# A change to a kernel

A Trainium2 kernel in raw Bass. Each change is traced through the code before it is run; then its result is given, and at the end why.

## The inputs

From the reference program:

~~~python
D_MODEL = 1024
BATCH = 1
SEQ = 256
DEPTH = 2
DEC_BATCH = 1
DEC_SEQ = 256
PAST_LEN = 128
CHUNK = 128
A_GROUPS = 8
A_WIDTH = D_MODEL
A_GROUP_DIM = A_WIDTH // A_GROUPS
B_HEADS = 8
B_HEAD_DIM = D_MODEL // (2 * B_HEADS)
B_WIDTH = B_HEADS * 2 * B_HEAD_DIM
Q_BLOCK = 128
ATTN_SCALE = B_HEAD_DIM ** -0.5
N_BUCKETS = 32
MAX_DIST = 128
D_FF = 2816
CONV_W = 3
EPS = 1e-6
SPLITS = (A_WIDTH, 2 * A_WIDTH, 2 * A_WIDTH + B_WIDTH, 2 * A_WIDTH + 2 * B_WIDTH,
          2 * A_WIDTH + 3 * B_WIDTH, 2 * A_WIDTH + 3 * B_WIDTH + D_MODEL)
IN_COLS = 2 * A_WIDTH + 3 * B_WIDTH + 2 * D_MODEL
kernel_name = "hybrid_sgu_diffattn_encoder"
_drawn_inputs = setup_inputs
def setup_inputs(seed: int = 0) -> dict:
    key = jax.random.key(seed)
    ks = jax.random.split(key, 20)
    f32 = jnp.float32
    nrm = lambda k, shape, scale: jax.random.normal(k, shape, f32) * scale
    return {
        "x_prompt": nrm(ks[0], (BATCH, SEQ, D_MODEL), 1.0),
        "x_sample": nrm(ks[1], (DEC_BATCH, DEC_SEQ, D_MODEL), 1.0),
        "rel_bias": nrm(ks[2], (N_BUCKETS, B_HEADS), 0.5),
        "g_mix": 1.0 + nrm(ks[3], (DEPTH, D_MODEL), 0.02),
        "w_in": nrm(ks[4], (DEPTH, D_MODEL, IN_COLS), D_MODEL ** -0.5),
        "sgu_g": 1.0 + nrm(ks[5], (DEPTH, A_WIDTH), 0.02),
        "sgu_w": nrm(ks[6], (DEPTH, A_GROUPS, CHUNK, CHUNK), 0.5 * CHUNK ** -0.5),
        "sgu_b": 1.0 + nrm(ks[7], (DEPTH, A_GROUPS, CHUNK), 0.1),
        "lam_qk": nrm(ks[8], (DEPTH, 4, B_HEAD_DIM), 0.1),
        "sub_g": 1.0 + nrm(ks[9], (DEPTH, 2 * B_HEAD_DIM), 0.02),
        "w_br": nrm(ks[10], (DEPTH, 2, A_WIDTH, D_MODEL), A_WIDTH ** -0.5),
        "w_out": nrm(ks[11], (DEPTH, D_MODEL, D_MODEL), D_MODEL ** -0.5),
        "g_ffn": 1.0 + nrm(ks[12], (DEPTH, D_MODEL), 0.02),
        "w_up": nrm(ks[13], (DEPTH, D_MODEL, 2 * D_FF), D_MODEL ** -0.5),
        "conv_w": nrm(ks[14], (DEPTH, CONV_W, 2 * D_FF), CONV_W ** -0.5),
        "conv_b": nrm(ks[15], (DEPTH, 2 * D_FF), 0.02),
        "w_down": nrm(ks[16], (DEPTH, D_FF, D_MODEL), D_FF ** -0.5),
        "g_final": 1.0 + nrm(ks[17], (D_MODEL,), 0.02),
    }
def setup_inputs(seed=0):
    import zlib
    import numpy as np
    out = dict(_drawn_inputs(seed))
    spreads = {}
    factors = {'sgu_g': 8.0, 'sub_g': 5.281, 'g_ffn': 3.088, 'conv_b': 2.908, 'g_final': 2.869}
    for name, (base, spread) in spreads.items():
        noise = np.random.default_rng([zlib.crc32(name.encode()), seed]).standard_normal(out[name].shape)
        drawn = base * np.exp(spread * noise) if base else spread * noise
        out[name] = __import__('jax').numpy.asarray(drawn.astype(out[name].dtype))
    for name, factor in factors.items():
        out[name] = (out[name] * factor).astype(out[name].dtype)
    return out
~~~

## The kernel

This version passes the check below. Parts that the changes do not touch are left out, as marked.

~~~python
import math
import numpy as np
import concourse.bass as bass
from concourse import mybir
F32 = mybir.dt.float32
F32R = mybir.dt.float32r
ALU = mybir.AluOpType
ACT = mybir.ActivationFunctionType
AX = mybir.AxisListType
LN_EXP = "natural_log_exp_and_others"
P = 128
D_MODEL = 1024
KT = D_MODEL // P
SEQ = 256
REQS = 2
N = REQS * SEQ
TOK = N // P
DEPTH = 2
HEADS = 8
GROUPS = 8
D_FF = 2816
FT = D_FF // P
CONV_W = 3
EPS = 1e-6
N_BUCKETS = 32
MAX_DIST = 128
ATTN_SCALE = 64 ** -0.5
CW = 256
PAIRS = D_MODEL // CW
# ... lines 30 to 38 left out
S_D = S_F + 2 * FSLOT
SLOTS = S_D + 3 * PAIRS
HALVES = 2 * SLOTS
EVACS = 2 * S_D + 2 * PAIRS
UNITS = 4 * HEADS
assert SLOTS % 2 == 0
def kd(s):
    s %= SLOTS
    return KD_BESIDE if 4 <= s < S_M1 else KD_FIRST if s < 4 else KD_REST
# ... lines 48 to 51 left out
C_FIRST = C_FFN + KT
C_SUB = C_FIRST + KT
C_ONE = C_SUB + 1
C_LAM = C_ONE + 1
C_SUBS = C_LAM + 1
NPAR = C_SUBS + 1
ROWS2 = C_ONE - P
def lam_init(layer):
    return 0.8 - 0.6 * math.exp(-0.3 * layer)
def bucket_onehot():
    f = np.float32
    half = N_BUCKETS // 2
# ... lines 64 to 70 left out
def encoder_kernel(nc, x_prompt, x_sample, rel_bias, g_mix, w_in, sgu_g, sgu_w, sgu_b, lam_qk, sub_g,
                   w_br, w_out, g_ffn, w_up, conv_w, conv_b, w_down, g_final, y_prompt, y_sample):
    onehot = nc.inline_tensor(bucket_onehot(), "bucket_onehot")
    x_spill = nc.dram_tensor("x_spill", [P, KT, N], F32, kind="Internal")
    bias_rows = nc.dram_tensor("bias_rows", [HEADS, 2 * SEQ], F32, kind="Internal")
# ... lines 76 to 79 left out
    raw = [sb(f"raw{i}", 8 * i, [P, 8, CW]) for i in range(2)]
    w_hi = [sb(f"w_hi{i}", 16 + 8 * i, [P, 8, CW], F32R) for i in range(2)]
    w_lo = [sb(f"w_lo{i}", 32 + 8 * i, [P, 8, CW], F32R) for i in range(2)]
    xg_hi = sb("xg_hi", 48, [P, KT, N], F32R)
    xg_lo = sb("xg_lo", 64, [P, KT, N], F32R)
# ... lines 85 to 91 left out
    par_all = small("par_all", [P, DEPTH, NPAR])
    par = small("par", [P, NPAR])
    ident = small("ident", [P, P])
# ... lines 95 to 105 left out
    lam_s = small("lam_s", [P, DEPTH, 2])
    lam_e = small("lam_e", [P, DEPTH, 2])
# ... lines 108 to 118 left out
    x_res = sb("x_res", 135, [P, KT, N])
# ... lines 120 to 148 left out
    par_rows = sb("par_rows", 151, [P, DEPTH, 2, P])
    lam_in = sb("lam_in", 153, [P, DEPTH, 4, 64])
    lam_pr = sb("lam_pr", 155, [P, DEPTH, 2, 64])
    buckets = sb("buckets", 157, [N_BUCKETS, 2 * SEQ - 1])
    table = sb("table", 159, [N_BUCKETS, HEADS])
    bias_v = sb("bias_v", 187, [HEADS, 2 * SEQ])
    gain_fin = sb("gain_fin", 199, [P, D_MODEL])
    y_tok = sb("y_tok", 151, [P, TOK, D_MODEL])
    bank = [nc.alloc_psum_tensor(f"bank{i}", [P, 512], F32) for i in range(8)]
    LOGIT, TRANS, HEAD = 4, 6, 7
    HEAD_SUM = LOGIT
    def f32(ap):
        return ap.bitcast(F32)
# ... lines 162 to 164 left out
    raw_in = [sem(f"raw_in{i}") for i in range(2)]
    hi_split = sem("hi_split")
    lo_vector = sem("lo_vector")
    lo_pool = sem("lo_pool")
    proj_done = sem("proj_done")
    evacuated = sem("evacuated")
    xg_hi_ok, xg_lo_ok = sem("xg_hi_ok"), sem("xg_lo_ok")
# ... lines 172 to 176 left out
    par_ok = sem("par_ok")
# ... lines 178 to 195 left out
    x_in = [sem(f"x_in{t}") for t in range(TOK)]
    x_kept = sem("x_kept")
    lam_in_ok, table_in, bias_out = sem("lam_in_ok"), sem("table_in"), sem("bias_out")
    par_in = [sem(f"par_in{i}") for i in range(DEPTH)]
    setup_t, setup_c, par_t = sem("setup_t"), sem("setup_c"), sem("par_t")
    lam_pr_ok, lam_s_ok, lam_e_ok, lam_ok = sem("lam_pr_ok"), sem("lam_s_ok"), sem("lam_e_ok"), sem("lam_ok")
    gain_in, y_t, y_tok_ok, y_out = sem("gain_in"), sem("y_t"), sem("y_tok_ok"), sem("y_out")
    y_ok = [sem(f"y_ok{i}") for i in range(2)]
    Y_ORDER = range(TOK)
# ... lines 205 to 222 stand in the diff
    def _(sp):
        for t in range(TOK):
            src = (x_prompt, x_sample)[t // 2]
            sp.dma_start(x_tok[:, t, :], src[0, (t % 2) * P:(t % 2 + 1) * P, :]).then_inc(x_in[t], 16)
        for l in range(DEPTH):
            def load(s, src, off=0, n=8):
                sp.wait_ge(lo_vector, l * SLOTS + off + (s + 1))
                sp.wait_ge(lo_pool, l * SLOTS + off + (s + 1))
                sp.dma_start(raw[s % 2][:, 0:n, :], src).then_inc(raw_in[s % 2], 16)
            def block_of(w, col, kt=(0, 8)):
                v = w[bass.ds(l, 1)].rearrange("a (t p) c -> p (a t) c", p=P)
                return v[:, kt[0]:kt[0] + kt[1], bass.ds(col, CW)]
            br = w_br.rearrange("l b k c -> l (b k) c")
# ... lines 236 to 245 stand in the diff
                        sp.wait_ge(sguw_t, l * 2 + 2)
                        sp.wait_ge(bias_out, 16)
                        toeplitz = bass.AP(bias_rows, 0, [[1, P], [2 * SEQ, HEADS], [1, 3 * P]])
                        sp.dma_start(bias_t[:, :, :], toeplitz).then_inc(bias_in, 16)
            for j in range(0, PAIRS // 2):
                for n in range(2):
                    load(S_U + n, block_of(w_in, (2 * j + n) * CW + COL_U), off=2 * j)
            load(S_M1, block_of(w_in, COL_GB))
            load(S_M1 + 1, block_of(br, 0, (KT, KT)))
            gain_row = sgu_g[bass.ds(l, 1)].rearrange("a d -> (a d)").partition_broadcast(P)
            sbias_row = sgu_b[bass.ds(l, 1)].rearrange("a g t -> (a g t)").partition_broadcast(P)
            sp.wait_ge(qk_done, l * UNITS + UNITS)
            sp.dma_start(gain_b[:, :], gain_row)\
              .then_inc(sgu_in, 16)
            sp.dma_start(sbias_b[:, :, :].rearrange("p g t -> p (g t)"), sbias_row)\
# ... lines 261 to 267 left out
            sp.wait_ge(ya_lo_ok, l * 8 + 8)
            sp.dma_start(x_res[:, :, :], x_spill.ap()).then_inc(reloaded, 16)
# ... lines 270 to 279 left out
        sp.wait_ge(lo_vector, DEPTH * SLOTS + 1)
        sp.wait_ge(lo_pool, DEPTH * SLOTS + 1)
        sp.dma_start(raw[0][:, :, :], w_in[0, :, 0:CW].rearrange("(t p) c -> p t c", p=P)).then_inc(raw_in[0], 16)
        sp.wait_ge(g_lo_ok, DEPTH * FT)
        sp.dma_start(gain_fin[:, :], g_final.partition_broadcast(P)).then_inc(gain_in, 16)
        sp.wait_ge(spilled, 16 * DEPTH)
        for n, t in enumerate(Y_ORDER):
            sp.wait_ge(y_ok[n % 2], n // 2 + 1)
            y = (y_prompt, y_sample)[t // 2]
            sp.dma_start(y[0, (t % 2) * P:(t % 2 + 1) * P, :], y_tok[:, t, :]).then_inc(y_out, 16)
        sp.wait_ge(y_out, 16 * TOK)
    @block.gpsimd
    def _(pool):
        nc.gpsimd.memset(ident[:, :], 0.0).then_inc(ident_ok, 1)
# ... lines 294 to 296 left out
        nc.gpsimd.memset(junk[:, :], 0.0).then_inc(lo_pool, 2)
# ... lines 298 to 310 left out
        for l in range(DEPTH):
# ... lines 312 to 316 left out
            def k_parts(p, half):
                t, hi, lo = qk_f32[half], k_hi[(2 * p + half) % 3], k_lo[(2 * p + half) % 3]
                pool.wait_ge(qk_hi_ok, l * 16 + 4 * p + (half + 3))
                for m in range(2):
                    rows = slice(64 * m, 64 * m + 64)
# ... lines 322 to 356 left out
    def _(sc):
        def norm_operands(norm, m, ready, scale):
            sc.wait_ge(evacuated, ready)
            nc.scalar.activation(xg_hi[:, m, :], x_res[:, m, :], ACT.Identity, scale=scale).then_inc(xg_hi_ok, 1)
# ... lines 361 to 364 left out
            nc.scalar.activation(sq[m % 2][:, :], x_res[:, m, :], ACT.Square).then_inc(sq_ok, 1)
        def split_slot(l, s, off=0, n=8, free=True):
            sc.wait_ge(raw_in[s % 2], (l * SLOTS + off) * 8 + 16 * (s // 2 + 1))
            if free:
                sc.wait_ge(proj_done, proj_n(l, s - 2, 1, 2 * off))
            nc.scalar.activation(w_hi[s % 2][:, 0:kd(s), :], raw[s % 2][:, 0:kd(s), :], ACT.Copy).then_inc(hi_split, 1)
            nc.scalar.activation(w_hi[s % 2][:, kd(s):n, :], raw[s % 2][:, kd(s):n, :], ACT.Copy).then_inc(hi_split, 1)
        def norm_rms(norm):
            sc.wait_ge(ss_done, norm + 1)
            nc.scalar.activation(ln_buf[:, :], bank[HEAD][:, :], ACT.Ln, scale=1.0 / D_MODEL, bias=eps[:, :])\
# ... lines 375 to 416 stand in the diff
                split_slot(l, s, off, n, free)
            def qk_hi(p, o):
                h, t = 2 * p + o % 2, qk_f32[o % 2]
                sc.wait_ge(evacuated, evac_n(l, slot_evac(S_R + 4 * p + o // 2, o % 2)))
                if h >= 3:
                    sc.wait_ge(qk_done, l * UNITS + 4 * (h - 2))
                if (p, o) == (0, 3):
                    sc.wait_ge(spilled, l * 16 + 16)
                for m in range(2):
                    rows, other = slice(64 * m, 64 * m + 64), slice(64 - 64 * m, 128 - 64 * m)
                    dst = (q_st if o < 2 else k_hi)[h % 3]
                    last = nc.scalar.activation(dst[rows, m, :], t[rows, :], ACT.Copy)
                    if o >= 2:
                        last = nc.scalar.activation(dst[other, m, :], t[rows, :], ACT.Copy)
                last.then_inc(qk_hi_ok, 1)
            def exps(r, i):
                a = 8 * r + i
                sc.wait_ge(max_ok, l * UNITS + a + 1)
                for m in range(2):
                    nc.scalar.activation(logit[i % 2][:, m, :], logit[i % 2][:, m, :], ACT.Exp,
# ... lines 437 to 446 left out
            def head_out(h):
                if h:
                    sc.wait_ge(yb_lo_ok, l * HEADS + h)
                sc.wait_ge(pv_done, l * 16 + 2 * h + 2)
                nc.scalar.activation(head_o[:, :], bank[HEAD][:, :], ACT.Copy).then_inc(head_o_ok, 1)
                sc.wait_ge(head_o_ok, l * HEADS + h + 1)
                nc.scalar.activation(head_sq[:, :], head_o[:, :], ACT.Square).then_inc(head_sq_ok, 1)
            def head_norm(h):
                sc.wait_ge(head_ss, l * HEADS + h + 1)
                nc.scalar.activation(head_rms[:, :], bank[HEAD_SUM][:, :], ACT.Ln, scale=1.0 / P, bias=eps[:, :])\
                  .then_inc(head_ln_ok, 1)
                sc.wait_ge(head_ln_ok, l * HEADS + h + 1)
                nc.scalar.activation(head_rms[:, :], head_rms[:, :], ACT.Exp, scale=-0.5).then_inc(head_rms_ok, 1)
            def head_hi(h):
                sc.wait_ge(head_y_ok, l * HEADS + h + 1)
                nc.scalar.activation(yb_hi[:, h, :], head_o[:, :], ACT.Copy).then_inc(yb_hi_ok, 1)
            def va_squares(p, half):
                sc.wait_ge(evacuated, evac_n(l, slot_evac(S_R + 4 * p + 3, half)))
# ... lines 465 to 470 left out
            def attention_window(r, i):
# ... lines 472 to 484 left out
                    exps(r, i + 1)
                elif r + 1 < PAIRS:
                    exps(r + 1, 0)
                if i == 6:
                    head_out(2 * r)
            for i in range(8):
                if i % 2 == 0:
# ... lines 492 to 497 stand in the diff
                    for b in range(2):
                        sc.wait_ge(sguw_t, l * 2 + b + 1)
                        nc.scalar.activation(sgu_t[:, 4 * b:4 * b + 4, :],
                                             bank[LOGIT + b][:, :].rearrange("p (g t) -> p g t", g=4), ACT.Copy)\
                          .then_inc(sguw_ok, 1)
                if i == 7:
                    va_squares(0, 0)
# ... lines 505 to 525 left out
            def sigmoid(s, off, half):
                sc.wait_ge(evacuated, evac_n(l, slot_evac(s, half)) + 2 * off)
                nc.scalar.activation(gate[half][:, :], gate[half][:, :], ACT.Sigmoid).then_inc(gate_ok, 1)
            def gating_hi(j, half):
                sc.wait_ge(mix_y_ok, l * 8 + j * 2 + (half + 1))
                nc.scalar.activation(ya_hi[:, bass.ds(2 * j + half, 1), :].rearrange("p a n -> p (a n)"),
                                     mix[half][:, :], ACT.Copy).then_inc(ya_hi_ok, 1)
# ... lines 533 to 590 left out
            def gated_hi(i, half):
                sc.wait_ge(gated_ok, (l * FSLOT + i) * 2 + (half + 1))
                nc.scalar.activation(g_hi[:, bass.ds(2 * i + half, 1), :].rearrange("p a n -> p (a n)")
                                     if not isinstance(i, int) else g_hi[:, 2 * i + half, :],
                                     gated[half][:, :], ACT.Copy).then_inc(g_hi_ok, 1)
# ... lines 596 to 599 left out
            for j in range(PAIRS):
# ... lines 601 to 603 left out
                for half in range(2):
                    m = 2 * j + half
                    norm_operands(2 * l + 2, m, evac_n(l, down_evac(j, half)), par[:, C_NEXT + m:C_NEXT + m + 1])
        sc.wait_ge(ss_done, 2 * DEPTH + 1)
        nc.scalar.activation(ln_buf[:, 0:TOK], bank[HEAD][:, :].rearrange("p (t q) -> p t q", t=TOK)[:, :, 0], ACT.Ln,
                             scale=1.0 / D_MODEL, bias=eps[:, :]).then_inc(log_ok, 1)
        sc.wait_ge(log_ok, 2 * DEPTH + 1)
        nc.scalar.activation(rms_col[:, :], ln_buf[:, 0:TOK], ACT.Exp, scale=-0.5).then_inc(rms_ok, 1)
        sc.wait_ge(rms_ok, 2 * DEPTH + 1)
        sc.wait_ge(y_tok_ok, KT)
        for t in Y_ORDER[1::2]:
            nc.scalar.activation(y_tok[:, t, :], y_tok[:, t, :], ACT.Copy, scale=rms_col[:, t:t + 1]).then_inc(y_ok[1], 1)
    @block.vector
    def _(ve):
        nc.vector.memset(ones[:, :], 1.0).then_inc(consts, 1)
        nc.vector.memset(eps[:, :], EPS).then_inc(consts, 1)
# ... lines 620 to 628 stand in the diff
            ve.wait_ge(evacuated, ready)
            ve.wait_ge(xg_hi_ok, norm * KT + (m + 1))
# ... lines 631 to 685 stand in the diff
                nc.vector.tensor_tensor(w_lo[p_][:, 0:kd(s), :], raw[p_][:, 0:kd(s), :], f32(w_hi[p_][:, 0:kd(s), :]),
                                        ALU.subtract).then_inc(lo_vector, 1)
            def qk_lo(p, o):
                h, t = 2 * p + o % 2, qk_f32[o % 2]
                hi, lo = ((q_st, q_st) if o < 2 else (k_hi, k_lo))
                ve.wait_ge(qk_hi_ok, l * 16 + 4 * p + (o + 1))
                for m in range(2):
                    rows, other = slice(64 * m, 64 * m + 64), slice(64 - 64 * m, 128 - 64 * m)
                    last = nc.vector.tensor_tensor(lo[h % 3][other, m, :], t[rows, :], f32(hi[h % 3][rows, m, :]),
                                                   ALU.subtract)
                last.then_inc(qk_lo_vector, 1)
            def per_token(ap, t, n):
                return rms_col[:, t:t + 2].unsqueeze(2).to_broadcast([P, 2, n])
            def evac_round(p, n, half):
                s = S_R + 4 * p + n
                b = bank[2 * (s % 2) + half]
                ve.wait_ge(proj_done, proj_n(l, s, half))
                if n < 2:
# ... lines 704 to 709 left out
                    nc.vector.tensor_tensor(qk_f32[half][:, :], b[:, :], rms[:, :], ALU.mult).then_inc(evacuated, 1)
                else:
# ... lines 712 to 718 left out
                    nc.vector.tensor_tensor(dst, b[:, :].rearrange("p (t c) -> p t c", t=2),
                                            per_token(rms_col, t, CW), ALU.mult).then_inc(evacuated, 1)
            def softmax_in(r, i):
# ... lines 722 to 726 left out
                last = 3 * P - 1 - (P - qt * P)
                rel = bias_t[:, head:head + 1, last:last - SEQ if last >= SEQ else None:-1].to_broadcast([P, 2, SEQ])
                nc.vector.scalar_tensor_tensor(
                    logit[i % 2][:, :, :], bank[LOGIT + i % 2][:, :].rearrange("p (m k) -> p m k", m=2),
                    ATTN_SCALE, rel, ALU.mult, ALU.add).then_inc(biased, 1)
# ... lines 732 to 734 left out
            def softmax_out(r, i):
# ... lines 736 to 739 left out
                nc.vector.tensor_tensor(map_wt[i % 2][:, :], map_wt[i % 2][:, :], par[:, C_ONE:C_LAM + 1], ALU.mult)\
# ... lines 741 to 744 left out
                nc.vector.tensor_scalar(attn[i % 2][:, :], logit[i % 2][:, 1, :], map_wt[i % 2][:, 1:2], None,
                                        ALU.mult).then_inc(map1_ok, 1)
                ve.wait_ge(map1_ok, l * UNITS + a + 1)
                nc.vector.scalar_tensor_tensor(attn[i % 2][:, :], logit[i % 2][:, 0, :], map_wt[i % 2][:, 0:1],
                                               attn[i % 2][:, :], ALU.mult, ALU.add).then_inc(attn_ok, 1)
            def head_y_(h):
                if h:
                    ve.wait_ge(yb_lo_ok, l * HEADS + h)
                ve.wait_ge(head_rms_ok, l * HEADS + h + 1)
                nc.vector.scalar_tensor_tensor(head_o[:, :], head_o[:, :], par[:, C_SUBS:C_SUBS + 1],
                                               head_rms[:, :], ALU.mult, ALU.mult).then_inc(head_y_ok, 1)
            def head_lo(h):
# ... lines 757 to 763 stand in the diff
                if 1 <= i <= 4:
                    qk_lo(0, i - 1)
                evac_round(0, i // 2, i % 2)
                if i == 2:
# ... lines 768 to 773 stand in the diff
                for i in range(8):
                    if i % 2 == 0:
                        split(4 * (r + 1) + i // 2 + 1)
                    softmax_out(r, i)
                    if i + 1 < 8:
                        softmax_in(r, i + 1)
                    elif r + 1 < PAIRS:
# ... lines 781 to 793 left out
                    else:
                        s, half = S_U + i // 2, i % 2
                        ve.wait_ge(proj_done, proj_n(l, s, half))
                        nc.vector.tensor_tensor(u_t[:, i, :], bank[2 * (s % 2) + half][:, :], rms[:, :], ALU.mult)\
                          .then_inc(evacuated, 1)
                    if r == PAIRS - 1 and i == 3:
                        ve.wait_ge(va_sq_ok, l * 16 + 16)
                        nc.vector.tensor_reduce(va_rms[:, :], va_sq[:, :, :], AX.X, ALU.add).then_inc(va_sum_ok, 1)
            head_y_(HEADS - 2)
            head_lo(HEADS - 2)
            def spatial_gating(j, last_head=False):
# ... lines 805 to 808 left out
                for t in range(TOK):
                    nc.vector.scalar_tensor_tensor(
                        va_n[:, t, :], va[:, bass.ds(j, 1), t, :].rearrange("p a c -> p (a c)"), va_rms[:, t:t + 1],
                        gain_b[:, bass.ds(j * CW, CW)], ALU.mult, ALU.mult).then_inc(va_n_ok, 1)
                split(S_M1 + 1, off=2 * j)
                for half in range(2):
                    ve.wait_ge(evacuated, evac_n(l, slot_evac(S_M1 - 1, half)) + 4 * j)
                    ve.wait_ge(proj_done, proj_n(l, S_M1, half, 4 * j))
                    nc.vector.tensor_tensor(gate[half][:, :], bank[half][:, :], rms[:, :], ALU.mult)\
                      .then_inc(evacuated, 1)
# ... lines 819 to 931 left out
            for j in range(PAIRS):
# ... lines 933 to 935 left out
                for half in range(2):
                    m = 2 * j + half
                    ve.wait_ge(proj_done, proj_n(l, S_D + 3 * j + 2, half))
                    nc.vector.tensor_tensor(x_res[:, m, :], bank[2 * (j % 2) + half][:, :], x_res[:, m, :], ALU.add)\
                      .then_inc(evacuated, 1)
                    split_x(2 * l + 2, m, evac_n(l, down_evac(j, half)), par[:, C_NEXT + m:C_NEXT + m + 1])
        ve.wait_ge(gain_in, 16)
        for m in range(KT):
            ve.wait_ge(y_t, m + 1)
            nc.vector.tensor_tensor(y_tok[:, :, m * P:(m + 1) * P],
                                    bank[Y_BANKS[m % 5]][:, :].rearrange("p (t c) -> p t c", t=TOK),
                                    gain_fin[:, m * P:(m + 1) * P].unsqueeze(1).to_broadcast([P, TOK, P]),
                                    ALU.mult).then_inc(y_tok_ok, 1)
        ve.wait_ge(y_tok_ok, KT)
        ve.wait_ge(rms_ok, 2 * DEPTH + 1)
        for t in Y_ORDER[0::2]:
            nc.vector.tensor_scalar(y_tok[:, t, :], y_tok[:, t, :], rms_col[:, t:t + 1], None, ALU.mult)\
              .then_inc(y_ok[0], 1)
    @block.tensor
    def _(pe):
        pe.wait_ge(ident_ok, 2)
        pe.wait_ge(consts, 2)
        def turn_parameters(l):
# ... lines 959 to 989 stand in the diff
            def split_ready_rest(s, off=0):
                pe.wait_ge(lo_pool, l * SLOTS + off + (s + 3))
            def product(out, s, half, x_hi, x_lo, kt, k0=0, first=True, last=True, before_k=None, k_pool=None):
                cols, w = slice(half * P, (half + 1) * P), s % 2
                for k in range(kt):
                    if k == kd(s) and k_pool is not None:
                        k_pool()
                    if before_k is not None:
                        before_k(k)
                    a = k0 + k
                    nc.tensor.matmul(out, w_hi[w][:, k, cols], x_hi[:, a, :], start=first and k == 0, stop=False)
                    nc.tensor.matmul(out, w_hi[w][:, k, cols], x_lo[:, a, :], start=False, stop=False)
                    mm = nc.tensor.matmul(out, w_lo[w][:, k, cols], x_hi[:, a, :], start=False,
                                          stop=last and k == kt - 1)
                return mm
# ... lines 1005 to 1012 stand in the diff
                    split_ready(s, off)
                bank_free(s, half, off)
                product(bank[2 * w + half][:, :], s, half, x_hi, x_lo, KT, before_k=before_k,
                        k_pool=(lambda: split_ready_rest(s, off)) if half == 0 else None).then_inc(proj_done, 1)
            def token_half(s, half):
                w = s % 2
                if half == 0:
                    split_ready(s)
                bank_free(s, half)
                for a in range(2):
                    t = slice((2 * half + a) * P, (2 * half + a + 1) * P)
                    out = bank[2 * w + half][:, a * CW:(a + 1) * CW]
                    for k in range(KT):
                        if k == kd(s) and half == 0 and a == 0:
                            split_ready_rest(s)
                        nc.tensor.matmul(out, xg_hi[:, k, t], w_hi[w][:, k, :], start=k == 0, stop=False)
                        nc.tensor.matmul(out, xg_lo[:, k, t], w_hi[w][:, k, :], start=False, stop=False)
                        mm = nc.tensor.matmul(out, xg_hi[:, k, t], w_lo[w][:, k, :], start=False, stop=k == KT - 1)
                mm.then_inc(proj_done, 1)
# ... lines 1032 to 1034 left out
            def logits(r, i):
# ... lines 1036 to 1044 left out
                if a >= 10 and a % 4 == 2:
                    pe.wait_ge(head_ln_ok, l * HEADS + (a - 6) // 4)
                q0 = req * SEQ + qt * P
                for m in range(2):
                    for k_part in (k_hi, k_lo):
                        mm = nc.tensor.matmul(bank[LOGIT + i % 2][:, m * SEQ:(m + 1) * SEQ], q_st[h][:, m, q0:q0 + P],
                                              k_part[h][:, m, req * SEQ:(req + 1) * SEQ],
                                              start=k_part is k_hi, stop=k_part is k_lo)
                mm.then_inc(qk_done, 1)
            def turn(r, i):
# ... lines 1055 to 1058 left out
                for kt in range(2):
                    mm = nc.tensor.transpose(bank[TRANS][:, kt * P:(kt + 1) * P], attn[i % 2][:, kt * P:(kt + 1) * P],
                                             ident[:, :])
                mm.then_inc(trans_done, 1)
            def values(r, j):
                hh, req, st, n = j // 2, j % 2, r % 2, 4 * r + j
                pe.wait_ge(attn_t_ok, l * UNITS + 2 * n + 2)
                if j == 0:
                    pe.wait_ge(evacuated, evac_n(l, slot_evac(S_R + 4 * r + 2, 1)))
                if req == 0 and n:
                    pe.wait_ge(head_o_ok, l * HEADS + n // 2)
                for kt in range(2):
                    mm = nc.tensor.matmul(bank[HEAD][:, req * SEQ:(req + 1) * SEQ],
                                          v_tok[st][:, 2 * req + kt, hh * P:(hh + 1) * P], attn_t[j % 2][:, kt, :],
                                          start=kt == 0, stop=kt == 1)
                mm.then_inc(pv_done, 1)
            def head_sum(h):
                pe.wait_ge(head_sq_ok, l * HEADS + h + 1)
                pe.wait_ge(biased, l * UNITS + min(4 * h + 9, UNITS))
                nc.tensor.matmul(bank[HEAD_SUM][:, :], ones[:, :], head_sq[:, :], start=True, stop=True).then_inc(head_ss, 1)
            def x_ready(norm):
# ... lines 1080 to 1100 stand in the diff
                            if g % 4 == 3:
                                mm.then_inc(sguw_t, 1)
            pe.wait_ge(rms_col_ok, l + 1)
            logits(0, 0)
            logits(0, 1)
            for r in range(PAIRS):
                for i in range(8):
                    n, half = i // 2, i % 2
                    s = S_R + 4 * (r + 1) + n
                    if n < 2 or r == PAIRS - 1:
                        feature_half(s, half, xg_hi, xg_lo)
# ... lines 1112 to 1115 left out
                    elif r:
# ... lines 1117 to 1129 left out
            def mixing(j):
                pe.wait_ge(va_n_ok, l * 16 + 4 * j + 4)
                if isinstance(j, int):
                    pe.wait_ge(head_ln_ok, l * HEADS + HEADS)
                for half in range(2):
                    for n in range(TOK):
                        mm = nc.tensor.matmul(bank[LOGIT + half][:, n * P:(n + 1) * P], va_n[:, n, half * P:(half + 1) * P],
                                              sgu_t[:, bass.ds(2 * j + half, 1), :].rearrange("p a t -> p (a t)"),
                                              start=True, stop=True)
                    mm.then_inc(mixed, 1)
# ... lines 1140 to 1145 left out
            feature_half(S_M1 + 1, 0, yb_hi, yb_lo,
                         before_k=lambda k: pe.wait_ge(yb_lo_ok, l * HEADS + (k + 1)))
# ... lines 1148 to 1173 left out
            with pe.Fori(1, FSLOT) as i:
                for n in range(2):
                    for half in range(2):
                        feature_half(S_F + n, half, xg_hi, xg_lo, 2 * i)
            with pe.Fori(0, PAIRS // 2) as jj:
                for jn in range(2):
                    for c, (k0, n) in enumerate(DCH):
                        s = S_D + 3 * jn + c
                        split_ready(s, 6 * jj)
                        for half in range(2):
                            if c == 0:
                                if jn == 0:
                                    pe.wait_ge(evacuated, evac_n(l, slot_evac(S_D - 2, half)) + jj * 4)
                                else:
                                    pe.wait_ge(evacuated, evac_n(l, slot_evac(S_D - 1, half)) + jj * 4)
                            if half == 0:
                                pe.wait_ge(g_lo_ok, l * FT + (k0 + n))
                            product(bank[2 * jn + half][:, :], s, half, g_hi, g_lo, n, k0, first=c == 0, last=c == 2,
                                    k_pool=(lambda: split_ready_rest(s, 6 * jj)) if half == 0 else None)\
                                .then_inc(proj_done, 1)
        for m in range(KT):
            if m == 6:
                pe.wait_ge(sum_ok, (2 * DEPTH + 1) * (KT - 1))
                for t in range(TOK):
# ... lines 1198 to 1204 stand in the diff
                mm = nc.tensor.transpose(bank[Y_BANKS[m % 5]][:, t * P:(t + 1) * P], x_res[:, m, t * P:(t + 1) * P],
                                         ident[:, :])
            mm.then_inc(y_t, 1)
    block.__exit__(None, None, None)
_INS = ["x_prompt", "x_sample", "rel_bias", "g_mix", "w_in", "sgu_g", "sgu_w", "sgu_b", "lam_qk", "sub_g",
        "w_br", "w_out", "g_ffn", "w_up", "conv_w", "conv_b", "w_down", "g_final"]
_OUTS = [((1, SEQ, D_MODEL), "float32"), ((1, SEQ, D_MODEL), "float32")]
# ... lines 1212 to 1225 left out
~~~

## The check

Each version is built for the chip and then run in the instruction-level simulator with its race detector on. The run must end, and the outputs must be finite and agree with the reference within bounds. A version can fail by a data race, a semaphore race, a deadlock, NaN or inf, wrong values, a read of memory that it has not written, or a refusal by the build. The simulator fills memory that was never written with NaN and refuses most reads of bytes that still belong to an earlier tile.

## Change 1, to the kernel above

~~~diff
--- before.py
+++ after.py
@@ -205,18 +205,34 @@
     Y_BANKS = (4, 5, 6, 0, 1)
     PAR_LOADS = 7
     X_BANK = (2, 3, 4, 5, 6, 7, 2, 3)
-    KEPT_LATE = (5, 4, 3, 2)
-    SETUP_EVACS = KT
+    KEPT = (0, 1, 6, 7, 5, 4, 3, 2)
     def evac_n(l, e):
-        return l * EVACS + (SETUP_EVACS + e + 1)
+        return l * EVACS + (e + 1)
     def slot_evac(s, half):
         return 2 * s + half
     def down_evac(pair, half):
         return 2 * S_D + 2 * pair + half
     def proj_n(l, s, half, off=0):
         return l * HALVES + off + (2 * s + half + 1)
+    def par_bank(l):
+        return bank[TRANS if l else 0]
     def units(i):
         return i // 4, (i // 2) % 2, i % 2
+    def load_parameters(queue, l):
+        cw = conv_w[l].rearrange("j (t p) -> (j t) p", p=P)
+        nxt = g_mix[l + 1] if l + 1 < DEPTH else g_final
+        rows = [(cw, CONV_W * 2 * FT), (conv_b[l].rearrange("(t p) -> t p", p=P), 2 * FT),
+                (nxt.rearrange("(t p) -> t p", p=P), KT), (g_ffn[l].rearrange("(t p) -> t p", p=P), KT),
+                (g_mix[l].rearrange("(t p) -> t p", p=P), KT), (sub_g[l:l + 1, :], 1)]
+        at = 0
+        for src, n in rows:
+            done = 0
+            while done < n:
+                k = min(n - done, P - (at + done) % P)
+                b, r = divmod(at + done, P)
+                queue.dma_start(par_rows[r:r + k, l, b, :], src[done:done + k, :]).then_inc(par_in[l], 16)
+                done += k
+            at += n
     block = nc.Block()
     block.__enter__()
     @block.sync
@@ -236,10 +252,21 @@
             mixing_w = sgu_w[bass.ds(l, 1)].rearrange("a g t s -> t (a g) s")
             for p in range(PAIRS):
                 for n, col in enumerate((COL_Q, COL_K, COL_VB, COL_VA)):
+                    if (l, p, n) == (0, 0, 1):
+                        sp.wait_ge(raw_in[0], 16)
                     load(S_R + 4 * p + n, block_of(w_in, col + CW * p))
+                    if (l, p, n) == (0, 0, 1):
+                        for layer in range(1, DEPTH):
+                            load_parameters(sp, layer)
+                        sp.dma_start(buckets[:, :], onehot.ap()).then_inc(table_in, 16)
+                        sp.dma_start(table[:, :], rel_bias).then_inc(table_in, 16)
+                        for layer in range(DEPTH):
+                            sp.dma_start(lam_in[:, layer, :, :].rearrange("p a d -> p (a d)"),
+                                         lam_qk[layer].rearrange("a d -> (a d)").partition_broadcast(P))\
+                              .then_inc(lam_in_ok, 16)
                     if (p, n) == (0, 2):
                         sp.wait_ge(xg_lo_ok, l * 16 + 8)
-                        sp.wait_ge(x_kept, len(KEPT_LATE))
+                        sp.wait_ge(x_kept, KT)
                         sp.dma_start(x_spill.ap(), x_res[:, :, :]).then_inc(spilled, 16)
                         sp.dma_start(sgu_raw[:, :, :], mixing_w).then_inc(sguw_in, 16)
                     if (p, n) == (1, 0):
@@ -375,42 +402,24 @@
               .then_inc(log_ok, 1)
             sc.wait_ge(log_ok, norm + 1)
             nc.scalar.activation(rms[:, :], ln_buf[:, :], ACT.Exp, scale=-0.5).then_inc(rms_ok, 1)
-        for l in range(DEPTH):
-            cw = conv_w[l].rearrange("j (t p) -> (j t) p", p=P)
-            nxt = g_mix[l + 1] if l + 1 < DEPTH else g_final
-            rows = [(cw, CONV_W * 2 * FT), (conv_b[l].rearrange("(t p) -> t p", p=P), 2 * FT),
-                    (nxt.rearrange("(t p) -> t p", p=P), KT), (g_ffn[l].rearrange("(t p) -> t p", p=P), KT),
-                    (g_mix[l].rearrange("(t p) -> t p", p=P), KT), (sub_g[l:l + 1, :], 1)]
-            at = 0
-            for src, n in rows:
-                done = 0
-                while done < n:
-                    k = min(n - done, P - (at + done) % P)
-                    b, r = divmod(at + done, P)
-                    nc.scalar.dma_start(par_rows[r:r + k, l, b, :], src[done:done + k, :]).then_inc(par_in[l], 16)
-                    done += k
-                at += n
-            nc.scalar.dma_start(lam_in[:, l, :, :].rearrange("p a d -> p (a d)"),
-                         lam_qk[l].rearrange("a d -> (a d)").partition_broadcast(P)).then_inc(lam_in_ok, 16)
-        nc.scalar.dma_start(buckets[:, :], onehot.ap()).then_inc(table_in, 16)
-        nc.scalar.dma_start(table[:, :], rel_bias).then_inc(table_in, 16)
+        load_parameters(nc.scalar, 0)
+        nc.scalar.preload_act_table_set(LN_EXP)
         sc.wait_ge(consts, 2)
         sc.wait_ge(setup_c, 2)
         for m in range(KT):
-            sc.wait_ge(setup_t, m + 1 if m < KT - 2 else m + 2)
+            if m in (2, 3):
+                if m == 2:
+                    sc.wait_ge(raw_in[0], 16)
+                part = slice(0, kd(0)) if m == 2 else slice(kd(0), KT)
+                nc.scalar.activation(w_hi[0][:, part, :], raw[0][:, part, :], ACT.Copy).then_inc(hi_split, 1)
+            sc.wait_ge(setup_t, m + 1)
             nc.scalar.activation(xg_hi[:, m, :], bank[X_BANK[m]][:, :], ACT.Identity,
                                  scale=par_all[:, 0, C_FIRST + m:C_FIRST + m + 1]).then_inc(xg_hi_ok, 1)
-            if m == 2:
-                split_slot(0, 0, free=False)
         for t in range(TOK):
             if t:
                 sc.wait_ge(sq_ok, t * (KT // TOK))
             nc.scalar.activation(x_sq[:, :], x_tok[:, t, :], ACT.Square, accum_out=x_ssq[:, t:t + 1])\
               .then_inc(sq_ok, KT // TOK)
-        sc.wait_ge(lam_s_ok, 1)
-        nc.scalar.activation(lam_e[:, :, :], lam_s[:, :, :], ACT.Exp).then_inc(lam_e_ok, 1)
-        sc.wait_ge(setup_c, 2 * DEPTH + 1)
-        nc.scalar.dma_start(bias_rows.ap()[:, 0:2 * SEQ - 1], bias_v[:, 0:2 * SEQ - 1]).then_inc(bias_out, 16)
         for l in range(DEPTH):
             nc.scalar.preload_act_table_set(LN_EXP)
             def split(s, off=0, n=8, free=True):
@@ -492,6 +501,11 @@
                     split(i // 2 + 1, free=i // 2 + 1 >= 2)
                 if i == 1:
                     norm_rms(2 * l)
+                if (l, i) == (0, 4):
+                    sc.wait_ge(lam_s_ok, 1)
+                    nc.scalar.activation(lam_e[:, :, :], lam_s[:, :, :], ACT.Exp).then_inc(lam_e_ok, 1)
+                    sc.wait_ge(setup_c, 2 * DEPTH + 1)
+                    nc.scalar.dma_start(bias_rows.ap()[:, 0:2 * SEQ - 1], bias_v[:, 0:2 * SEQ - 1]).then_inc(bias_out, 16)
                 if 1 <= i <= 4:
                     qk_hi(0, i - 1)
                 if i == 5:
@@ -620,9 +634,9 @@
         nc.vector.memset(par_all[:, :, C_ONE:C_ONE + 1], 1.0).then_inc(lo_vector, 2)
         def take_parameters(l):
             for b in range(2):
-                ve.wait_ge(par_t, 2 * l + b + 1)
+                ve.wait_ge(par_t, 2 * l + 2)
                 n = P if b == 0 else ROWS2
-                nc.vector.tensor_copy(par_all[:, l, b * P:b * P + n], bank[b][:, 0:n])\
+                nc.vector.tensor_copy(par_all[:, l, b * P:b * P + n], par_bank(l)[:, b * P:b * P + n])\
                   .then_inc(setup_c, 1)
         take_parameters(0)
         def split_x(norm, m, ready, gain):
@@ -631,55 +645,57 @@
             nc.vector.scalar_tensor_tensor(xg_lo[:, m, :], x_res[:, m, :], gain, f32(xg_hi[:, m, :]),
                                            ALU.mult, ALU.subtract).then_inc(xg_lo_ok, 1)
         def keep_x(m):
-            return nc.vector.tensor_copy(x_res[:, m, :], bank[X_BANK[m]][:, :])
+            nc.vector.tensor_copy(x_res[:, m, :], bank[X_BANK[m]][:, :]).then_inc(x_kept, 1)
         ve.wait_ge(setup_c, 2)
         for m in range(KT):
             ve.wait_ge(xg_hi_ok, m + 1)
             nc.vector.scalar_tensor_tensor(xg_lo[:, m, :], bank[X_BANK[m]][:, :], par_all[:, 0, C_FIRST + m:C_FIRST + m + 1],
                                            f32(xg_hi[:, m, :]), ALU.mult, ALU.subtract).then_inc(xg_lo_ok, 1)
             if m < 2:
-                keep_x(m).then_inc(evacuated, 3)
-            if m == 2:
-                for l in range(1, DEPTH):
-                    take_parameters(l)
-                ve.wait_ge(setup_t, KT - 1)
-                nc.vector.tensor_copy(bias_v[:, 0:2 * SEQ - 1], bank[0][0:HEADS, 0:2 * SEQ - 1]).then_inc(setup_c, 1)
-                ve.wait_ge(hi_split, 1)
-                nc.vector.tensor_tensor(w_lo[0][:, 0:kd(0), :], raw[0][:, 0:kd(0), :], f32(w_hi[0][:, 0:kd(0), :]),
-                                        ALU.subtract).then_inc(lo_vector, 1)
-        for m in (KT - 2, KT - 1):
-            keep_x(m).then_inc(evacuated, 1)
-        for m in KEPT_LATE:
-            keep_x(m).then_inc(x_kept, 1)
+                keep_x(m)
+        ve.wait_ge(hi_split, 1)
+        nc.vector.tensor_tensor(w_lo[0][:, 0:kd(0), :], raw[0][:, 0:kd(0), :], f32(w_hi[0][:, 0:kd(0), :]),
+                                ALU.subtract).then_inc(lo_vector, 1)
+        for m in KEPT[2:5]:
+            keep_x(m)
         ve.wait_ge(sq_ok, KT)
         for t in range(TOK):
             diag = nc.vector.tensor_scalar(sq_sum[:, t * P:(t + 1) * P], ident[:, :], x_ssq[:, t:t + 1], None, ALU.mult)
         diag.then_inc(sum_ok, KT - 1)
-        ve.wait_ge(lam_in_ok, 16 * DEPTH)
-        pairs = lam_in[:, :, :, :].rearrange("p l (m two) d -> p l m two d", two=2)
+        for m in KEPT[5:]:
+            keep_x(m)
+        def first_parameters():
+            for layer in range(1, DEPTH):
+                take_parameters(layer)
+            ve.wait_ge(setup_t, KT + 1)
+            nc.vector.tensor_copy(bias_v[:, 0:2 * SEQ - 1], bank[LOGIT][0:HEADS, 0:2 * SEQ - 1]).then_inc(setup_c, 1)
+            ve.wait_ge(lam_in_ok, 16 * DEPTH)
+            pairs = lam_in[:, :, :, :].rearrange("p l (m two) d -> p l m two d", two=2)
+            for layer in range(DEPTH):
+                nc.vector.tensor_tensor(lam_pr[:, layer], pairs[:, layer, :, 0, :], pairs[:, layer, :, 1, :], ALU.mult)\
+                  .then_inc(lam_pr_ok, 1)
+            ve.wait_ge(lam_pr_ok, DEPTH)
+            nc.vector.tensor_reduce(lam_s[:, :, :], lam_pr[:, :, :, :], AX.X, ALU.add).then_inc(lam_s_ok, 1)
+        def first_lambda():
+            ve.wait_ge(lam_e_ok, 1)
+            for layer in range(DEPTH):
+                nc.vector.tensor_tensor(lam_s[:, layer, 0:1], lam_e[:, layer, 1:2], lam_e[:, layer, 0:1], ALU.subtract)\
+                  .then_inc(lam_ok, 1)
+            ve.wait_ge(lam_ok, DEPTH)
+            for layer in range(DEPTH):
+                nc.vector.tensor_scalar(par_all[:, layer, C_LAM:C_LAM + 1], lam_s[:, layer, 0:1], -lam_init(layer), None, ALU.add)\
+                  .then_inc(lam_ok, 1)
+            ve.wait_ge(setup_c, 2 * DEPTH)
+            for layer in range(DEPTH):
+                nc.vector.tensor_scalar(par_all[:, layer, C_SUBS:C_SUBS + 1], par_all[:, layer, C_SUB:C_SUB + 1],
+                                        1.0 - lam_init(layer), None, ALU.mult).then_inc(lam_ok, 1)
+            ve.wait_ge(lam_ok, 3 * DEPTH)
         for l in range(DEPTH):
-            nc.vector.tensor_tensor(lam_pr[:, l], pairs[:, l, :, 0, :], pairs[:, l, :, 1, :], ALU.mult)\
-              .then_inc(lam_pr_ok, 1)
-        ve.wait_ge(lam_pr_ok, DEPTH)
-        nc.vector.tensor_reduce(lam_s[:, :, :], lam_pr[:, :, :, :], AX.X, ALU.add).then_inc(lam_s_ok, 1)
-        ve.wait_ge(lam_e_ok, 1)
-        for l in range(DEPTH):
-            nc.vector.tensor_tensor(lam_s[:, l, 0:1], lam_e[:, l, 1:2], lam_e[:, l, 0:1], ALU.subtract)\
-              .then_inc(lam_ok, 1)
-        ve.wait_ge(lam_ok, DEPTH)
-        for l in range(DEPTH):
-            nc.vector.tensor_scalar(par_all[:, l, C_LAM:C_LAM + 1], lam_s[:, l, 0:1], -lam_init(l), None, ALU.add)\
-              .then_inc(lam_ok, 1)
-        ve.wait_ge(setup_c, 2 * DEPTH)
-        for l in range(DEPTH):
-            nc.vector.tensor_scalar(par_all[:, l, C_SUBS:C_SUBS + 1], par_all[:, l, C_SUB:C_SUB + 1],
-                                    1.0 - lam_init(l), None, ALU.mult).then_inc(lam_ok, 1)
-        ve.wait_ge(lam_ok, 3 * DEPTH)
-        for l in range(DEPTH):
-            par_of_l = par_all[:, bass.ds(l, 1), :].rearrange("p a c -> p (a c)")
-            ve.wait_ge(xg_lo_ok, l * 16 + 8)
-            nc.vector.tensor_copy(par[:, :], par_of_l)\
-              .then_inc(par_ok, 1)
+            def take_layer():
+                nc.vector.tensor_copy(par[:, :], par_all[:, l, :]).then_inc(par_ok, 1)
+            if l:
+                ve.wait_ge(xg_lo_ok, l * 16 + 8)
+                take_layer()
             def split(s, off=0):
                 p_ = s % 2
                 ve.wait_ge(hi_split, 2 * (l * SLOTS + off) + (2 * s + 1))
@@ -757,7 +773,6 @@
                 ve.wait_ge(yb_hi_ok, l * HEADS + h + 1)
                 nc.vector.tensor_tensor(yb_lo[:, h, :], head_o[:, :], f32(yb_hi[:, h, :]), ALU.subtract)\
                   .then_inc(yb_lo_ok, 1)
-            ve.wait_ge(par_ok, l + 1)
             for i in range(8):
                 if i % 2 == 0:
                     split(i // 2 + 1)
@@ -768,6 +783,12 @@
                     ve.wait_ge(rms_t, l + 1)
                     nc.vector.tensor_copy(rms_col[:, :], bank[HEAD][:, :].rearrange("p (t q) -> p t q", t=TOK)[:, :, 0])\
                       .then_inc(rms_col_ok, 1)
+                if (l, i) == (0, 3):
+                    first_parameters()
+                if (l, i) == (0, 5):
+                    first_lambda()
+                    take_layer()
+            ve.wait_ge(par_ok, l + 1)
             for r in range(PAIRS):
                 if r == 0:
                     softmax_in(0, 0)
@@ -959,31 +980,58 @@
             pe.wait_ge(par_in[l], 16 * PAR_LOADS)
             for b in range(2):
                 n = P if b == 0 else ROWS2
-                nc.tensor.transpose(bank[b][:, 0:n], par_rows[0:n, l, b, :], ident[0:n, 0:n])\
+                nc.tensor.transpose(par_bank(l)[:, b * P:b * P + n], par_rows[0:n, l, b, :], ident[0:n, 0:n])\
                   .then_inc(par_t, 1)
         def turn_x(t, m):
             return nc.tensor.transpose(bank[X_BANK[m]][:, t * P:(t + 1) * P], x_tok[:, t, m * P:(m + 1) * P], ident[:, :])
+        def keep_busy(n):
+            for _ in range(n):
+                nc.tensor.transpose(bank[1][:, 0:P], ident[:, :], ident[:, :])
+        keep_busy(18)
         for t in range(TOK - 1):
             pe.wait_ge(x_in[t], 16)
             for m in range(KT - 2):
                 turn_x(t, m)
+            keep_busy(5)
         turn_parameters(0)
         pe.wait_ge(x_in[TOK - 1], 16)
         for m in range(KT - 2):
             turn_x(TOK - 1, m).then_inc(setup_t, 1)
-        for l in range(1, DEPTH):
-            pe.wait_ge(setup_c, 2 * l)
-            turn_parameters(l)
-        pe.wait_ge(table_in, 32)
-        pe.wait_ge(setup_c, 2 * DEPTH - 1)
-        nc.tensor.matmul(bank[0][0:HEADS, 0:2 * SEQ - 1], table[:, :], buckets[:, :], start=True, stop=True)\
-          .then_inc(setup_t, 1)
-        for m in (KT - 2, KT - 1):
-            pe.wait_ge(evacuated, 3 * (m - KT + 3))
-            for t in range(TOK):
-                last = turn_x(t, m)
-            last.then_inc(setup_t, 1)
-        pe.wait_ge(setup_c, 2 * DEPTH + 1)
+        keep_busy(14)
+        def first_slot():
+            halves = [slice(half * P, (half + 1) * P) for half in range(2)]
+            def high(k, w, x):
+                for half in range(2):
+                    nc.tensor.matmul(bank[half][:, :], w[:, k, halves[half]], x[:, k, :],
+                                     start=k == 0 and x is xg_hi, stop=False)
+            pe.wait_ge(setup_c, 2)
+            for k in range(KT - 2):
+                pe.wait_ge(hi_split, 1 if k < kd(0) else 2)
+                pe.wait_ge(xg_hi_ok, k + 1)
+                high(k, w_hi[0], xg_hi)
+            for m in (KT - 2, KT - 1):
+                pe.wait_ge(x_kept, m - KT + 3)
+                for t in range(TOK):
+                    last = turn_x(t, m)
+                last.then_inc(setup_t, 1)
+            for k in range(KT - 2):
+                pe.wait_ge(xg_lo_ok, k + 1)
+                high(k, w_hi[0], xg_lo)
+            for k in (KT - 2, KT - 1):
+                pe.wait_ge(xg_hi_ok, k + 1)
+                high(k, w_hi[0], xg_hi)
+            for k in (KT - 2, KT - 1):
+                pe.wait_ge(xg_lo_ok, k + 1)
+                high(k, w_hi[0], xg_lo)
+            for half in range(2):
+                for k in range(KT):
+                    if half == 0 and k == 0:
+                        pe.wait_ge(lo_vector, 3)
+                    if half == 0 and k == kd(0):
+                        pe.wait_ge(lo_pool, 3)
+                    mm = nc.tensor.matmul(bank[half][:, :], w_lo[0][:, k, halves[half]], xg_hi[:, k, :],
+                                          start=False, stop=k == KT - 1)
+                mm.then_inc(proj_done, 1)
         for l in range(DEPTH):
             def split_ready(s, off=0):
                 pe.wait_ge(lo_vector, l * SLOTS + off + (s + 3))
@@ -1005,8 +1053,10 @@
             def bank_free(s, half, off=0):
                 if s >= 2:
                     pe.wait_ge(evacuated, evac_n(l, slot_evac(s - 2, half)) + 2 * off)
+                elif l:
+                    pe.wait_ge(evacuated, evac_n(l, 2 * s + half - 4))
                 else:
-                    pe.wait_ge(evacuated, evac_n(l, 2 * s + half - 4))
+                    pe.wait_ge(x_kept, 3 + half)
             def feature_half(s, half, x_hi, x_lo, off=0, before_k=None):
                 w = s % 2
                 if half == 0:
@@ -1080,21 +1130,31 @@
                 return lambda k: pe.wait_ge(xg_lo_ok, norm * KT + (k + 1))
             for n in range(4):
                 for half in range(2):
-                    if n < 2:
+                    if (l, n) == (0, 0):
+                        if half == 0:
+                            first_slot()
+                    elif n < 2:
                         feature_half(S_R + n, half, xg_hi, xg_lo,
                                      before_k=x_ready(2 * l) if n + half == 0 else None)
                     else:
                         token_half(S_R + n, half)
                     if n == 0 and half == 1:
-                        pe.wait_ge(par_ok, l + 1)
                         sum_partitions(2 * l)
                     if n == 1 and half == 0:
                         pe.wait_ge(rms_ok, 2 * l + 1)
                         for t in range(TOK):
                             mm = nc.tensor.transpose(bank[HEAD][:, t * P:(t + 1) * P], rms[:, t * P:(t + 1) * P], ident[:, :])
                         mm.then_inc(rms_t, 1)
+                    if (l, n, half) == (0, 1, 1):
+                        pe.wait_ge(x_kept, KT)
+                        for layer in range(1, DEPTH):
+                            turn_parameters(layer)
+                        pe.wait_ge(table_in, 32)
+                        nc.tensor.matmul(bank[LOGIT][0:HEADS, 0:2 * SEQ - 1], table[:, :], buckets[:, :], start=True, stop=True)\
+                          .then_inc(setup_t, 1)
                     if n == 2 and half == 0:
                         pe.wait_ge(sguw_in, l * 16 + 16)
+                        pe.wait_ge(setup_c, 2 * DEPTH + 1)
                         for g in range(GROUPS):
                             mm = nc.tensor.transpose(bank[LOGIT + g // 4][:, (g % 4) * P:(g % 4 + 1) * P], sgu_raw[:, g, :],
                                                      ident[:, :])
@@ -1198,7 +1258,7 @@
                     mm = nc.tensor.matmul(bank[HEAD][:, t * P:(t + 1) * P], sq_sum[:, t * P:(t + 1) * P], ones[:, :],
                                           start=True, stop=True)
                 mm.then_inc(ss_done, 1)
-            pe.wait_ge(evacuated, SETUP_EVACS + (DEPTH - 1) * EVACS + down_evac(m // 2, m % 2) + 1)
+            pe.wait_ge(evacuated, (DEPTH - 1) * EVACS + down_evac(m // 2, m % 2) + 1)
             if m >= 5:
                 pe.wait_ge(y_tok_ok, m - 4)
             for t in range(TOK):
~~~

### Trace

1. The hunks in order.
 - Constants: `SETUP_EVACS` goes, `KEPT` orders the copies, `par_bank` gives bank 0 for layer 0 and bank 6 for layer 1, and `load_parameters` issues the row DMAs.
 - SP: a `raw_in[0]` wait; layer 1 rows, `buckets`, `table` and `lam_in` loaded after slot 1; `x_kept` threshold KT.
 - ACT setup: only layer 0 rows, a table preload, slot 0 split around m = 2, 3, lambda work removed.
 - ACT loop: `lam_e` and the `bias_rows` store at (0, 4).
 - DVE: one-bank parameter copies, `keep_x` on `x_kept`, setup deferred to i = 3 and i = 5, `take_layer`.
 - PE: `keep_busy`, `first_slot`, a new `bank_free` arm, and the layer 1 turn plus bias matmul at (0, 1, 1); the `par_ok` wait removed, a `setup_c` wait added.

2. Evacuation counts. The old setup gave `evacuated` 3+3+1+1 = 8, matching `SETUP_EVACS = KT`. Now no setup line increments it, and `evac_n(0, 0)` is 1. The first `evac_round(0, 0, 0)` gives 1 and i = 3 gives 4. `qk_hi(0, 3)` waits for slot 1 half 1, e = 3, value 4. The tail wait also loses the constant. The numbering agrees throughout the printed lines.

3. Parameter loads. The row counts are 132, 44, 8, 8, 8 and 1. The first source splits 128 + 4, so there are 7 DMAs, equal to `PAR_LOADS = 7`. Layer 1 reaches `par_in[1]` = 112 from SP alone. `table_in` gets 32 and `lam_in_ok` gets 32. Every new DMA sits on SP after slot 1's load, whose `lo_vector` and `lo_pool` thresholds of 2 are met by the initial memsets. SP's wait `raw_in[0]` 16 is met by slot 0. Can slot 2's increment mix with it? Slot 2's load waits `lo_vector` 3, which follows DVE's slot 0 split, which follows ACT's own `raw_in` wait; the order is closed.

4. Banks during setup. `keep_busy` writes bank 1 only, and nothing reads it before `first_slot` starts it with `start=True`. Layer 0 parameters land in bank 0, columns 0:128 and 128:128+ROWS2. DVE waits `par_t` 2, so PE is finished there. `first_slot` waits `setup_c` 2 before writing bank 0. Banks 2 to 7 take m = 0 to 5. Is bank 2 free when m = 6 is turned into it? PE waits `x_kept` 1, `keep_x(0)` follows DVE's own read, and DVE waited for ACT's read through `xg_hi_ok` 1. For m = 7 the threshold is 2, bank 3. Closed.

5. `first_slot` sums. For k = 0 the high matmul starts bank 0 and bank 1 once each. Later products have `start=False`. The two groups are in separate banks, and the Trainium skill's PSUM page makes the zero region one bank, so turning m = 6, 7 into banks 2 and 3 disturbs neither. Each k from 0 to 7 gets hi·hi, hi·lo and lo·hi: k = 0..5 before and after the turns, then 6 and 7. The low weights wait `lo_vector` 3 and `lo_pool` 3, the initial 2 plus slot 0. Each half increments `proj_done` once, giving 1 and 2, as `proj_n(0, 0, half)` asks.

6. Can ACT and PE wait on each other around m = 6? PE needs `xg_hi_ok` 6 and `hi_split` 2. ACT supplies both by m = 5: the parts at m = 2 and 3 need only `raw_in[0]`. PE then needs `x_kept` 1 and 2 from DVE's first trips, gives `setup_t` 7 and 8, and ACT goes on. DVE's m = 6 waits `xg_hi_ok` 7. No cycle.

7. Slot 1 and the sum bank. `bank_free` at l = 0, s = 1 waits `x_kept` 3 for bank 2 and 4 for bank 3. The order is 0, 1, then `KEPT[2:5]` = 6, 7, 5, then 4, 3, 2; counts 3 and 4 are m = 6 and 7, the last users. Bank 7 held m = 5, count 5, before `diag` raises `sum_ok` by 7. The body of `sum_partitions` is left out, but the printed final sum waits that same semaphore.

8. Banks 4 and 6 at (0, 1, 1). PE waits `x_kept` 8, so m = 2 (bank 4) and m = 4 (bank 6) are copied. The transposes give `par_t` 3 and 4; the bias matmul gives `setup_t` 9 = KT + 1. DVE copies both parts and `bias_v`, reaching `setup_c` 5. PE waits for 5 before its sgu transposes overwrite bank 4. Later attention transposes in bank 6 are behind the same wait.

9. Deferred lambda chain. DVE at i = 3 has done evacuation 4, then waits on PE's (0, 1, 1) work, which follows slot 1 half 1. That half needs DVE's `split(1)` at i = 0. DVE gives `lam_s_ok`. ACT at i = 4 splits slot 3 first (`proj_done` 4, met), then takes `lam_s_ok` and `setup_c` 5. DVE's i = 4 `qk_lo(0, 3)` then gets `qk_hi_ok` 4, and i = 5 gets `lam_e_ok`. SP's spill needs `x_kept` 8, given before the loop. The chain runs through.

10. `par` readers. The removed PE wait guarded no PE read of `par`. Evacuations 0 to 7 use `rms` or `rms_col`. `take_layer` at l = 0 follows `lam_ok` 6 and `setup_c` 4, and the `par_ok` wait stands before `softmax_in(0, 0)`. At l = 1 the copy keeps `xg_lo_ok` 24, so the previous layer's ACT scale reads are behind it.

11. Buffer lifetimes. `par_rows`, `lam_in`, `buckets` (151 to 159) and `bias_v` (187) now live until i = 3 or 4 while ACT writes `q_st[0]`, `q_st[1]` and `k_hi[0]`, and SP loads `sgu_raw`. Their addresses are in left-out lines. `v_tok` and `va` evacuations come after i = 3 on DVE. `bias_t` waits `bias_out`. The printed lines show no overlap.

12. Forecast: the counts, banks and cross-engine waits all close. The riskiest new access is the bias matmul into bank 4 inside the layer, closed by `x_kept` KT before it and `setup_c` 2·DEPTH+1 after it. The residue is the longer life of the setup buffers over an unprinted layout. A pass is expected.

Verdict before the run: it passes the check (chance of passing: 75 in 100).

### Result

The version passed the check. It also gave the right result on a Trainium2 chip.

## Why change 1 passed

A near version failed with a data race:

~~~text
PsumBankConflict: PSUM bank conflict (core 0): DVE READ(bank0) and the earlier PE WRITE(bank0) both use PSUM bank 0, partitions 0-31, and nothing orders them: the earlier instruction is PE instruction #53 and engine DVE is only synchronized with PE instructions through #52.
Prior Instruction I-5297 :  PE Matmult out=[dt.float32@bank0_set+128:[[512, 128], [1, 73]]] in=[dt.float32@ident_60_set:[[128, 73], [1, 73]], dt.float32@par_rows_137_set+128:[[512, 73], [1, 128]]] start_tensor_calc=True stop_tensor_calc=True is_transpose=True tile_size=(128, 128) tile_position=(0, 0)  update:S[par_t]++1
[cut]
~~~

From that version to this one:

~~~diff
--- before.py
+++ after.py
@@ -635,5 +635,5 @@
         def take_parameters(l):
             for b in range(2):
-                ve.wait_ge(par_t, 2 * l + b + 1)
+                ve.wait_ge(par_t, 2 * l + 2)
                 n = P if b == 0 else ROWS2
                 nc.vector.tensor_copy(par_all[:, l, b * P:b * P + n], par_bank(l)[:, b * P:b * P + n])\
~~~

The place that could most easily have broken is the layer parameter turn. `par_bank(l)` puts both transposes of a layer into one PSUM bank: `par_bank(l)[:, b * P:b * P + n]`, bank 0 for layer 0 and bank 6 for layer 1. Before the change each transpose had its own `bank[b]`, so waiting `2 * l + b + 1` sufficed: DVE read bank 0 while PE wrote bank 1.

With a shared bank, that old threshold lets DVE copy the first columns after `par_t` 1 while PE is still writing columns from 128 of the same bank. The near version kept it and failed so: DVE's read of bank 0 is ordered only through PE #52, and PE #53 is the transpose writing `bank0_set+128` with 73 columns, the b = 1 turn that does `S[par_t]++1`. The columns are disjoint; the bank is not.

`ve.wait_ge(par_t, 2 * l + 2)` makes both copies wait for both transposes: 2 for layer 0, 4 for layer 1. Afterwards PE waits `setup_c` 2 before `first_slot` writes bank 0.

The rule is in the message and in the Trainium skill's PSUM page, which says two engines on one bank and 32-partition quadrant collide even at disjoint columns. The near version on the chip: not run.

The trace in hindsight. The forecast was right. Step 4 decided it: "DVE waits `par_t` 2, so PE is finished there", which is the line the near version lacks; step 8 carries it to bank 6 with `par_t` 3 and 4, though without quoting DVE's wait of 4. Step 4 never says that the two transposes were in separate banks before, so it passes the real trap without naming it.



Step 11 rested on left-out addresses, and step 7 on the left-out body of `sum_partitions`. The pass settles, for the simulator, that the longer lives of `par_rows`, `lam_in`, `buckets` and `bias_v` meet no conflict there; the chip run gave the right result.

To carry over. When a change packs outputs that had separate PSUM banks into one bank, recheck each reader's wait: it must cover every write by another engine into that bank and quadrant that does not itself wait for the read, not only the write of the columns it reads.
